# Two transformer-style layers with differential attention, retention, cross-attention, recurrence and FFNs

A Trainium2 kernel in Tile, and a series of changes to it. Each change is traced through the code, then its result is given.

The kernel runs two layers over 256 tokens of width 2048, with the residual held in `xt`. Weights stream by DMA through `wraw`; `push` splits each piece into a rounded part and a remainder, mostly in `whi` and `wlo`, and `half` hands the pieces to `gemm_fm`, `gemm_tm` or `gemm_q`, which accumulate in `psg` and `pss`. `gemm_q` forms the gate and up projections by a seven-product block scheme, chosen per unit by `KINDS`. Attention heads, norms and transposes are generators in `bg`, and each `tick()` inside a GEMM advances them one step, which fixes their place in program order. Activations, operands and scratch share the 54 slots of tag "t" in `tpool`; the framework derives every semaphore and slot release from the order in which the code reads and writes tiles.

## The inputs

The reference program's inputs, by name, type and shape:

~~~text
x: float32 [1, 256, 2048]
mem: float32 [1, 256, 2048]
norm_mix_g: float32 [1, 2048]
w_in: float32 [1, 2048, 6144]
lambda_q1: float32 [1, 128]
lambda_k1: float32 [1, 128]
lambda_q2: float32 [1, 128]
lambda_k2: float32 [1, 128]
da_subln_g: float32 [1, 256]
w_o: float32 [1, 2048, 2048]
norm_x_g: float32 [1, 2048]
norm_mem_g: float32 [1, 2048]
w_xq: float32 [1, 2048, 2048]
w_xk: float32 [1, 2048, 2048]
w_xv: float32 [1, 2048, 2048]
w_xo: float32 [1, 2048, 2048]
norm_ffn_g: float32 [1, 2048]
w_gate: float32 [1, 2048, 5632]
w_up: float32 [1, 2048, 5632]
w_down: float32 [1, 5632, 2048]
norm_f_g: float32 [2048]
norm1_g_2: float32 [1, 2048]
w_in_2: float32 [1, 2048, 4096]
gm_v_g_2: float32 [1, 1024]
gm_v_b_2: float32 [1, 1024]
gm_ws_2: float32 [1, 8, 128, 128]
gm_bs_2: float32 [1, 8, 128]
lru_conv_w_2: float32 [1, 4, 1024]
lru_conv_b_2: float32 [1, 1024]
lru_wa_2: float32 [1, 8, 128, 128]
lru_ba_2: float32 [1, 8, 128]
lru_wx_2: float32 [1, 8, 128, 128]
lru_bx_2: float32 [1, 8, 128]
lru_lambda_2: float32 [1, 1024]
gm_out_g_2: float32 [1, 1024]
lru_out_g_2: float32 [1, 1024]
w_out_2: float32 [1, 2048, 2048]
norm2_g_2: float32 [1, 2048]
ffn_w_up_2: float32 [1, 2048, 12288]
ffn_conv_w_2: float32 [1, 3, 12288]
ffn_conv_b_2: float32 [1, 12288]
ffn_w_down_2: float32 [1, 6144, 2048]
final_g_2: float32 [2048]
~~~

## The kernel

This version passes the check below.

~~~python
import math
from contextlib import ExitStack
import concourse.bass as bass
import concourse.tile as tile
from concourse import mybir
from concourse._compat import with_exitstack
F32 = mybir.dt.float32
F32R = mybir.dt.float32r
I32 = mybir.dt.int32
AF = mybir.ActivationFunctionType
ALU = mybir.AluOpType
AX = mybir.AxisListType
PSUM = bass.MemoryType.PSUM
P = 128
S = 256
D = 2048
KT = D // P
EPS = 1e-6
LN_EPS = 1e-5
LOOKAHEAD = 4
PARTS = [(0, 4), (4, 8), (8, 11)]
KINDS = "NSNSNSNN"
TAIL = 5
_COLS = [
    ("norm_mix_g", 16), ("norm_x_g", 16), ("norm_mem_g", 16), ("norm_ffn_g", 16),
    ("norm_f_g", 16), ("norm1_g_2", 16), ("norm2_g_2", 16), ("final_g_2", 16),
    ("da_subln_g", 2), ("lru_conv_w_2", 32), ("lru_conv_b_2", 8), ("lru_ba_2", 8),
    ("lru_bx_2", 8), ("lru_lambda_2", 8), ("gm_out_g_2", 8), ("lru_out_g_2", 8),
    ("ffn_conv_w_2", 288), ("ffn_conv_b_2", 96),
    ("gm_bs_2", 8),
    ("lambda_q1", 1), ("lambda_q2", 1), ("lambda_k1", 1), ("lambda_k2", 1),
]
_OFF = {}
_n = 0
for _name, _w in _COLS:
    _OFF[_name] = _n
    _n += _w
NPAR = _n
@with_exitstack
def tile_kernel(ctx, tc, x, xT, mem, memT, par, alibi, rdecay, ident_d, bc_rows, gm_wsT,
                lru_wa, lru_wx, w_in_f, w_in_t, w_o, w_xq, w_xk, w_xv, w_xo, w_gu, w_down,
                w_in2_f, w_in2_t, w_out2, w_up2, w_down2, out):
    nc = tc.nc
    V, A, T, G = nc.vector, nc.scalar, nc.tensor, nc.gpsimd
    cpool = ctx.enter_context(tc.tile_pool(name="cpool", bufs=1))
    wraw = ctx.enter_context(tc.tile_pool(name="wraw", bufs=3))
    wsum = ctx.enter_context(tc.tile_pool(name="wsum", bufs=2))
    whi = ctx.enter_context(tc.tile_pool(name="whi", bufs=5))
    wlo = ctx.enter_context(tc.tile_pool(name="wlo", bufs=5))
    tpool = ctx.enter_context(tc.tile_pool(name="tpool", bufs=54))
    spool = ctx.enter_context(tc.tile_pool(name="spool", bufs=8))
    psg = ctx.enter_context(tc.tile_pool(name="psg", bufs=4, space=PSUM))
    pss = ctx.enter_context(tc.tile_pool(name="pss", bufs=4, space=PSUM))
    cnt = [0]
    def nm(s):
        cnt[0] += 1
        return f"{s}_{cnt[0]}"
    def ft():
        return tpool.tile([P, 2, S], F32, tag="t", name=nm("f"))
    def rt():
        return tpool.tile([P, 2, S], F32R, tag="t", name=nm("r"))
    def flat(f):
        return f.rearrange("p a b -> p (a b)")
    class Pair:
        def __init__(self, joined):
            self.t = [rt(), rt()]
            self.joined = joined
        def hi(self, k):
            return self.t[k][:, 0, :] if self.joined else self.t[0][:, k, :]
        def lo(self, k):
            return self.t[k][:, 1, :] if self.joined else self.t[1][:, k, :]
        def both(self, k):
            return flat(self.t[k])
        def fill(self, src, gcols=None):
            if gcols is None and not self.joined:
                split(self.t[0], self.t[1], src)
            else:
                for k in range(2):
                    split(self.hi(k), self.lo(k), src[:, k, :], None if gcols is None else gcols[k])
            return self
    class Quad:
        def __init__(self, kind, src, gcols=None):
            f = ft()
            for k in range(2):
                if gcols is not None:
                    A.activation(f[:, k, :], src[:, k, :], AF.Identity, scale=gcols[k])
            if gcols is None:
                A.copy(f, src)
            self.raw = [rt(), rt()]
            split(self.raw[0], self.raw[1], f)
            A1, A2 = f[:, :, 0:P], f[:, :, P:]
            e = ft()
            if kind == "N":
                x = rt()
                V.tensor_tensor(e[:, :, 0:P], A1, A2, ALU.subtract)
                split(x[:, :, 0:P], x[:, :, P:], e[:, :, 0:P])
                self.x = [x[:, :, 0:P], x[:, :, P:]]
            else:
                b = e.rearrange("p a (b n) -> p (a b) n", b=2)
                V.tensor_tensor(b[:, 0, :], A2[:, 0, :], A2[:, 1, :], ALU.add)
                V.tensor_tensor(b[:, 2, :], A2[:, 0, :], A1[:, 0, :], ALU.subtract)
                V.tensor_tensor(b[:, 1, :], A1[:, 0, :], b[:, 0, :], ALU.subtract)
                V.tensor_tensor(b[:, 3, :], A1[:, 1, :], b[:, 1, :], ALU.add)
                x = [rt(), rt()]
                split(x[0], x[1], e)
                self.x = [t.rearrange("p a (b n) -> p (a b) n", b=2) for t in x]
        def blk(self, k, t):
            return [r[:, k, t * P:(t + 1) * P] for r in self.raw]
        def diff(self, k):
            return [r[:, k, :] for r in self.x]
        def sums(self, i):
            return [r[:, i, :] for r in self.x]
    def st(n=2):
        return spool.tile([P, 8], F32, tag="s", name=nm("s"), bufs=32)[:, :n]
    def gps():
        return psg.tile([P, 512], F32, tag="g", name=nm("pg"))
    def sps():
        return pss.tile([P, 512], F32, tag="p", name=nm("pp"))
    pr = cpool.tile([P, NPAR], F32, name="pr")
    xt = cpool.tile([P, 2, D], F32, name="xt")
    ident = cpool.tile([P, P], F32, name="ident")
    ones = cpool.tile([P, P], F32, name="ones")
    nc.sync.dma_start(out=pr[:, 0:16], in_=par[:, 0:16])
    mhalf = cpool.tile([P, 2], F32, name="mhalf")
    V.memset(ones, 1.0)
    V.memset(mhalf, -0.5)
    A.activation(st(1), mhalf[:, 0:1], AF.Square)
    def col(name, i=0):
        o = _OFF[name] + i
        return pr[:, o:o + 1]
    def cols(name, i, n):
        o = _OFF[name] + i
        return pr[:, o:o + n]
    def split(hi, lo, src, gcol=None):
        if gcol is None:
            A.copy(hi, src)
            V.tensor_tensor(lo, src, hi.bitcast(F32), ALU.subtract)
        else:
            A.activation(hi, src, AF.Identity, scale=gcol)
            V.scalar_tensor_tensor(lo, src, gcol, hi.bitcast(F32), ALU.mult, ALU.subtract)
    def xpose_split(src, c, gcols=None, joined=False, quad=None):
        pt = sps().rearrange("p (k s) -> p k s", k=2)
        for k in range(2):
            for t in range(2):
                T.transpose(pt[:, k, t * P:(t + 1) * P], src[t][:, c + k * P:c + (k + 1) * P], ident)
        if quad is not None:
            return Quad(quad, pt, gcols)
        return Pair(joined).fill(pt, gcols)
    def mm3(out, lh, rh, start, stop):
        T.matmul(out, lhsT=lh[0], rhs=rh[0], start=start, stop=False)
        T.matmul(out, lhsT=lh[0], rhs=rh[1], start=False, stop=False)
        T.matmul(out, lhsT=lh[1], rhs=rh[0], start=False, stop=stop)
    def rsqrt(v, n):
        y = st(n)
        G.tensor_tensor(y, v, mhalf[:, :n], ALU.pow)
        return y
    class Sq:
        def __init__(self, pieces):
            self.n = pieces
            self.acc = spool.tile([P, 2, 8], F32, tag="sq", name=nm("sq"), bufs=8)[:, :, :pieces]
        def add(self, t, i, ap):
            junk = spool.tile([P, 512], F32, tag="junk", name=nm("junk"), bufs=1)[:, :ap.shape[-1]]
            A.activation(junk, ap, AF.Square, accum_out=self.acc[:, t, i:i + 1])
        def mean(self, n):
            v = st()
            V.tensor_reduce(v, self.acc, AX.X, ALU.add)
            return v
        def rstd(self, n, eps=EPS):
            v = self.mean(n)
            V.tensor_scalar(v, v, 1.0 / n, eps, ALU.mult, ALU.add)
            return rsqrt(v, 2)
    def rows(c):
        d = flat(ft())[:, 0:S]
        for t in range(2):
            V.tensor_scalar(d[:, t * P:(t + 1) * P], ident, c[:, t:t + 1], None, ALU.mult)
        ps = sps()
        T.matmul(ps[:, 0:S], lhsT=ones, rhs=d, start=True, stop=True)
        r = spool.tile([P, S], F32, tag="rows", name=nm("rows"), bufs=3)
        A.copy(r, ps[:, 0:S])
        return r
    def bc2(r):
        return r.unsqueeze(1).to_broadcast([P, 2, S])
    seq = [(w_in_f, 0, u) for u in range(2)]
    for i in range(2):
        seq += [(w_in_f, g, u) for g in (2 * i, 2 * i + 1, 4 + 2 * i, 5 + 2 * i) for u in range(2)
                if g > 0]
        seq += [(w_in_t, i, u) for u in range(4)]
    seq += [(w_in_f, g, u) for g in range(8, 12) for u in range(2)]
    seq += [(w_in_t, g, u) for g in range(2, 6) for u in range(4)]
    seq += [(w_o, g, u) for g in range(4) for u in range(4)]
    seq += [(w_xk, g, u) for g in range(8) for u in range(2)]
    seq += [(w_xv, g, u) for g in range(4) for u in range(4)]
    seq += [(w_xq, g, u) for g in range(8) for u in range(2)]
    seq += [(w_xo, g, u) for g in range(4) for u in range(4)]
    for g0, g1 in PARTS:
        seq += [(w_gu, g, u) for g in range(g0, g1) for u in range(8)]
        seq += [(w_down, g, u) for g in range(4) for u in range(g0, g1)]
    seq += [(w_in2_t, 2 + g, u) for g in range(2) for u in range(4)]
    seq += [(w_in2_f, 4 + g, u) for g in range(4) for u in range(2)]
    seq += [(w_in2_f, g, u) for g in range(4) for u in range(2)]
    seq += [(w_in2_t, g, u) for g in range(2) for u in range(4)]
    seq += [(w_out2, g, u) for g in range(4) for u in range(4)]
    for i in range(2):
        seq += [(w_up2, g + o, u) for g in range(12 * i, 12 * i + 12) for o in (0, 24) for u in range(2)]
        seq += [(w_down2, g, u) for g in range(4) for u in range(6 * i, 6 * i + 6)]
    feed = []
    pos = [0, 0]
    def kind(w, u):
        return KINDS[u] if w is w_gu else "N"
    pieces = [(w, g, u, i) for w, g, u in seq for i in ((0, 1) if kind(w, u) == "N" else "acbd")]
    raws, last, sums = [], [None], {}
    def fetch():
        w, g, u = seq[pos[0]]
        raw = wraw.tile([P, 2048], F32, tag="w", name=nm("w"))
        n = 2 if pos[0] == 0 else 1
        for i in range(n):
            c = slice(2048 // n * i, 2048 // n * (i + 1))
            last[0] = nc.sync.dma_start(out=raw[:, c], in_=w[g, u][:, c])
        raws.append(raw)
        pos[0] += 1
    def push():
        w, g, u, i = pieces[pos[1]]
        if not raws:
            fetch()
        raw = raws[0]
        if i in (1, "d"):
            raws.pop(0)
        pos[1] += 1
        if pos[1] > len(pieces) - TAIL:
            hi, lo = [flat(rt()) for _ in range(2)], [flat(rt()) for _ in range(2)]
            for k in range(2):
                split(hi[k], lo[k], raw[:, 1024 * i + 512 * k:1024 * i + 512 * k + 512])
        else:
            if i == "c":
                hi, lo = flat(rt()), flat(rt())
            else:
                hi = whi.tile([P, 1024], F32R, tag="h", name=nm("wh"))
                lo = wlo.tile([P, 1024], F32R, tag="l", name=nm("wl"))
            b = raw.rearrange("p (b n) -> p b n", n=512)
            if i == "a":
                sums["b"] = wsum.tile([P, 2, 512], F32, tag="t", name=nm("wt"))
                V.tensor_tensor(sums["b"], b[:, 3:4, :].to_broadcast([P, 2, 512]), b[:, 0:3:2, :], ALU.subtract)
            if i == "c":
                d = sums["d"] = wsum.tile([P, 2, 512], F32, tag="t", name=nm("wt"))
                V.tensor_tensor(d[:, 0, :], sums["b"][:, 0, :], b[:, 2, :], ALU.subtract)
                V.tensor_tensor(d[:, 1, :], d[:, 0, :], b[:, 1, :], ALU.add)
            if i in ("b", "d"):
                src = sums.pop(i).rearrange("p b n -> p (b n)")
            else:
                src = raw[:, {0: slice(0, 1024), 1: slice(1024, 2048), "a": slice(0, 1024),
                              "c": slice(1024, 1536)}[i]]
            split(hi, lo, src)
        feed.append((w, g, u, i, hi, lo))
    def half(w, g, u, i, n):
        while pos[1] < len(pieces) and len(feed) < 1 + LOOKAHEAD:
            push()
        w_, g_, u_, i_, hi, lo = feed.pop(0)
        assert w_ is w and (g_, u_, i_) == (g, u, i)
        if isinstance(hi, list):
            return hi, lo
        return [[t[:, k * n:(k + 1) * n] for k in range(t.shape[-1] // n)] for t in (hi, lo)]
    bg = []
    def tick():
        for g in list(bg):
            try:
                next(g)
            except StopIteration:
                bg.remove(g)
    def spawn(gen, delay=0):
        def late():
            for _ in range(delay):
                yield
            yield from gen
        bg.append(late())
    def need(lst, i):
        while lst[i] is None:
            assert bg
            tick()
        return lst[i]
    def gemm_fm(wap, g, acts):
        ps = [gps(), gps()]
        nu = len(acts) // 4
        for u in range(nu):
            for h in range(2):
                hi, lo = half(wap, g, u, h, 256)
                ops = [need(acts, 4 * u + 2 * h + k // 2) for k in range(4)]
                begin, end = u == 0 and h == 0, u == nu - 1 and h == 1
                def full(m, k, stop):
                    T.matmul(ps[m], lhsT=hi[k][:, m * P:(m + 1) * P], rhs=ops[k].both(k % 2),
                             start=begin and k == 0, stop=stop, skip_group_check=True)
                def low(m, k):
                    T.matmul(ps[m][:, S:], lhsT=lo[k][:, m * P:(m + 1) * P], rhs=ops[k].hi(k % 2),
                             start=False, stop=False, skip_group_check=True)
                for m in range(2):
                    wide_first = begin or (m == 0 and not end)
                    if wide_first:
                        for k in range(4):
                            full(m, k, False)
                    for k in range(4):
                        low(m, k)
                    if not wide_first:
                        for k in range(4):
                            full(m, k, end and k == 3)
                tick()
        return ps
    def gemm_tm(wap, g, acts, k0=0, ps=None, tail=0):
        if ps is None:
            ps = [gps(), gps()]
        nu = len(acts) // 2
        later = []
        for u in range(nu):
            for h in range(2):
                hi, lo = half(wap, g, k0 + u, h, 512)
                a = need(acts, 2 * u + h)
                def part(t, u=u, h=h, hi=hi, lo=lo, a=a):
                    tsl = slice(t * P, (t + 1) * P)
                    for k in range(2):
                        mm3(ps[t], (a.hi(k)[:, tsl], a.lo(k)[:, tsl]), (hi[k], lo[k]),
                            u == 0 and h == 0 and k == 0, u == nu - 1 and h == 1 and k == 1)
                part(0)
                if 2 * u + h < 2 * nu - tail:
                    part(1)
                else:
                    later.append(part)
                tick()
        if tail:
            return lambda: [f(1) for f in later]
        return ps
    def gemm_q(wap, g, acts, sums_done):
        M = [None] * 8
        n = len(acts)
        ks = [kind(wap, u) for u in range(n)]
        total = {m: sum(1 if k == "S" else 2 if m in (2, 3, 4, 5) else 0 for k in ks) for m in range(1, 8)}
        done = [0] * 8
        def prod(m, a, b):
            if M[m] is None:
                M[m] = gps() if m in (2, 3, 4, 5) else sps()
            done[m] += 1
            mm3(M[m], a, b, done[m] == 1, done[m] == total[m])
        for u in range(n):
            a = need(acts, u)
            if ks[u] == "N":
                plan = [(0, [(2, 0, 0, 0), (2, 0, 1, 1), (4, 1, 0, 0), (4, 1, 1, 1)]),
                        (1, [(5, 1, 1, 0), (5, 1, 0, 1), (3, "D", 1, 0), (3, "D", 0, 1)])]
                for i, ops in plan:
                    hi, lo = half(wap, g, u, i, 512)
                    for m, t, k, b in ops:
                        prod(m, a.diff(k) if t == "D" else a.blk(k, t), (hi[b], lo[b]))
                    tick()
            else:
                plan = [("a", [(1, a.blk(0, 0), 0), (2, a.blk(1, 0), 1)]),
                        ("c", [(3, a.sums(3), 0)]),
                        ("b", [(5, a.sums(0), 0), (7, a.sums(2), 1)]),
                        ("d", [(6, a.sums(1), 0), (4, a.blk(1, 1), 1)])]
                for i, ops in plan:
                    hi, lo = half(wap, g, u, i, 512)
                    for m, x, b in ops:
                        prod(m, x, (hi[b], lo[b]))
                    if i in "cd":
                        tick()
            if "S" not in ks[u + 1:]:
                sums_done(M)
        return M
    def evac_fm(ps, r):
        f = ft()
        for m in range(2):
            A.copy(f[:, m, :], ps[m][:, S:])
            V.tensor_tensor(f[:, m, :], ps[m][:, 0:S], f[:, m, :], ALU.add)
        V.tensor_tensor(f, f, bc2(need(r, 0)), ALU.mult)
        return f
    def evac_tm(ps, c, func=AF.Identity):
        res = []
        for t in range(2):
            f = flat(ft())
            A.activation(f, ps[t], func, scale=need(c, 0)[:, t:t + 1])
            res.append(f)
        return res
    def evac_split(ps, c):
        res = []
        for t in range(2):
            hi, lo = flat(rt()), flat(rt())
            split(hi, lo, ps[t], need(c, 0)[:, t:t + 1])
            res.append((hi, lo))
        return res
    def xs(t, g):
        return xt[:, t, 512 * g:512 * g + 512]
    xrow = [xt[:, 0, :], xt[:, 1, :]]
    def add_x(ps, g):
        for t in range(2):
            V.tensor_tensor(xs(t, g), xs(t, g), ps[t], ALU.add)
    def operands(g, acts, gcols, kinds=None):
        for p in range(2):
            c = 4 * g + 2 * p
            acts[2 * g + p] = xpose_split(xrow, P * c, [gcols[:, c + j:c + j + 1] for j in range(2)], True,
                                          None if kinds is None else kinds[2 * g + p])
            yield
    def next_in(g, acts, sq, gcols, after=None, kinds=None):
        if acts is not None:
            for _ in operands(g, acts, gcols, kinds):
                pass
        for t in range(2):
            sq.add(t, g, xs(t, g))
        if after is not None:
            after(g)
        yield
    def stats(sq, rc, rr=None):
        rc[0] = sq.rstd(D)
        if rr is not None:
            yield
            rr[0] = rows(rc[0])
        yield
    def load(src, p):
        f = ft()
        nc.sync.dma_start(out=f, in_=src[:, 2 * p:2 * p + 2, :])
        return f
    def load_split(f, gname, p, sq):
        a = Pair(True).fill(f, [col(gname, 2 * p + j) for j in range(2)])
        s = ft()
        A.activation(s, f, AF.Square)
        if sq:
            G.tensor_tensor(sq[0], sq[0], s, ALU.add)
        else:
            sq.append(s)
        return a
    def col_stats(sq, n):
        tot = sps()
        for t in range(2):
            for j in range(2):
                T.matmul(tot[:, t:t + 1], lhsT=sq[:, j, t * P:(t + 1) * P],
                         rhs=ones[:, 0:1], start=(j == 0), stop=(j == 1))
        v = st()
        V.tensor_scalar(v, tot[:, 0:2], 1.0 / n, EPS, ALU.mult, ALU.add)
        return rsqrt(v, 2)
    fs, h_a, sq1 = [], [None] * 8, []
    def x_gen():
        n = 0
        for step in "LWLLSWLLS,SWLLS,SLS,SS":
            if step == "L":
                fs.append(load(xT, len(fs)))
            elif step == "W":
                fetch()
            elif step == "S":
                h_a[n] = load_split(fs[n], "norm_mix_g", n, sq1)
                n += 1
            else:
                yield
    spawn(x_gen())
    tick()
    nc.sync.dma_start(out=ident, in_=ident_d)
    nc.sync.dma_start(out=pr[:, 16:], in_=par[:, 16:])
    def big(src):
        a = [ft(), ft()]
        for i in range(2):
            nc.sync.dma_start(out=a[i], in_=src[:, 2 * i:2 * i + 2, :])
        return a
    ps_q = gemm_fm(w_in_f, 0, h_a)
    al = big(alibi)
    rs1c = [col_stats(sq1[0], D)]
    rs1 = [rows(rs1c[0])]
    lam_init = 0.8 - 0.6 * math.exp(-0.3 * 0)
    neglam = cpool.tile([P, 1], F32, name="neglam")
    gda = cpool.tile([P, 2], F32, name="gda")
    def lambda_gen():
        lp = st()
        V.tensor_tensor(lp, cols("lambda_q1", 0, 2), cols("lambda_k1", 0, 2), ALU.mult)
        V.tensor_scalar(gda, cols("da_subln_g", 0, 2), 1.0 - lam_init, None, ALU.mult)
        yield
        lps = sps()
        T.matmul(lps[:, 0:2], lhsT=ones, rhs=lp, start=True, stop=True)
        le = st()
        A.activation(le, lps[:, 0:2], AF.Exp)
        yield
        V.scalar_tensor_tensor(neglam, le[:, 0:1], -1.0, le[:, 1:2], ALU.mult, ALU.add)
        V.tensor_scalar(neglam, neglam, -lam_init, None, ALU.add)
        yield
    def av_stage(pT, v, off):
        po = sps().rearrange("p (t e) -> p t e", t=2)
        es = slice(off, off + 256)
        mm3(po[:, 0, :], parts(pT, slice(0, P)), parts(v[0], es), True, True)
        mm3(po[:, 1, :], parts(pT, slice(P, 2 * P)), parts(v[0], es), True, False)
        mm3(po[:, 1, :], parts(pT, slice(2 * P, 3 * P)), parts(v[1], es), False, True)
        sq = Sq(1)
        for t in range(2):
            sq.add(t, 0, po[:, t, :])
        vv = st()
        V.tensor_scalar(vv, sq.acc[:, :, 0], 1.0 / 256, EPS, ALU.mult, ALU.add)
        rr = rsqrt(vv, 2)
        o = ft()
        for t in range(2):
            A.activation(o[:, t, :], po[:, t, :], AF.Identity, scale=rr[:, t:t + 1])
        return o
    def parts(pair, sl):
        return [w[:, sl] for w in pair]
    def split_new(src):
        hi, lo = (flat(rt())[:, :src.shape[-1]] for _ in range(2))
        split(hi, lo, src)
        return hi, lo
    mixed = [None] * 8
    def diff_head(h, q, k, v):
        scs, sms = [], []
        for qt in range(2):
            nk = P * (qt + 1)
            ps = sps()[:, 0:2 * nk].rearrange("p (c k) -> p c k", c=2)
            for c in range(2):
                mm3(ps[:, c, :], parts((q.hi(c), q.lo(c)), slice(qt * P, (qt + 1) * P)),
                    parts((k.hi(c), k.lo(c)), slice(0, nk)), True, True)
            sc = ft()[:, :, 0:nk]
            V.scalar_tensor_tensor(sc, ps, P ** -0.5,
                                   al[h // 2][:, h % 2, S - nk:S].unsqueeze(1).to_broadcast([P, 2, nk]),
                                   ALU.mult, ALU.add)
            mx = st()
            V.tensor_reduce(mx, sc, AX.X, ALU.max, negate=True)
            sm = st()
            for c in range(2):
                A.activation(sc[:, c, :], sc[:, c, :], AF.Exp, bias=mx[:, c:c + 1],
                             accum_out=sm[:, c:c + 1])
            scs.append(sc)
            sms.append(sm)
            yield
        for sc, sm in zip(scs, sms):
            rc = st()
            V.reciprocal(rc, sm)
            V.tensor_tensor(rc[:, 1:2], rc[:, 1:2], neglam, ALU.mult)
            V.tensor_scalar(sc[:, 0, :], sc[:, 0, :], rc[:, 0:1], None, ALU.mult)
            V.scalar_tensor_tensor(sc[:, 0, :], sc[:, 1, :], rc[:, 1:2], sc[:, 0, :],
                                   ALU.mult, ALU.add)
        yield
        pT_ps = sps()
        for qt in range(2):
            for kt in range(qt + 1):
                T.transpose(pT_ps[:, (qt + kt) * P:(qt + kt + 1) * P],
                            scs[qt][:, 0, kt * P:(kt + 1) * P], ident)
        pT = split_new(pT_ps[:, 0:3 * P])
        yield
        o = av_stage(pT, v, (h % 2) * 256)
        yield
        yield
        yield
        mixed[h] = xpose_split([o[:, 0, :], o[:, 1, :]], 0, [gda[:, 0:1], gda[:, 1:2]])
        yield
    spawn(lambda_gen())
    for i in range(2):
        q, k = [None] * 2, [None] * 2
        for j in range(2):
            q[j] = Pair(False).fill(evac_fm(ps_q if i + j == 0 else gemm_fm(w_in_f, 2 * i + j, h_a), rs1))
        for j in range(2):
            k[j] = Pair(False).fill(evac_fm(gemm_fm(w_in_f, 4 + 2 * i + j, h_a), rs1))
        v = evac_split(gemm_tm(w_in_t, i, h_a), rs1c)
        for j in range(2):
            spawn(diff_head(2 * i + j, q[j], k[j], v), 3 * j)
    rp, ro = [None] * 4, [None] * 4
    def ret_scores(h, q, k):
        ps = sps()
        mm3(ps[:, 0:S], parts(k, slice(0, P)), q, True, True)
        mm3(ps[:, S:S + P], parts(k, slice(P, S)), parts(q, slice(P, S)), True, True)
        f = flat(ft())[:, 0:3 * P]
        V.tensor_tensor(f[:, 0:S], ps[:, 0:S], rd[h // 2][:, h % 2, :], ALU.mult)
        V.tensor_tensor(f[:, S:S + P], ps[:, S:S + P], rd[h // 2][:, h % 2, 0:P], ALU.mult)
        pT = split_new(f)
        rp[h] = pT
        yield
    def ret_av(h, v):
        ro[h] = av_stage(rp[h], v, (h % 2) * 256)
        yield
    def ret_gate(h, sr):
        for t in range(2):
            V.tensor_tensor(ro[h][:, t, :], ro[h][:, t, :], sr[t][:, 256 * (h % 2):256 * (h % 2) + 256],
                            ALU.mult)
        yield
        mixed[4 + h] = xpose_split([ro[h][:, 0, :], ro[h][:, 1, :]], 0)
        yield
    rq = [Pair(False).fill(evac_fm(gemm_fm(w_in_f, 8 + j, h_a), rs1)) for j in range(2)]
    rk = [None] * 2
    for j in range(2):
        rk[j] = Pair(False).fill(evac_fm(gemm_fm(w_in_f, 10 + j, h_a), rs1))
        if j == 0:
            rd = big(rdecay)
        for i in range(2):
            spawn(ret_scores(2 * j + i, (rq[j].hi(i), rq[j].lo(i)), (rk[j].hi(i), rk[j].lo(i))), i)
    for i in range(2):
        v = evac_split(gemm_tm(w_in_t, 2 + i, h_a), rs1c)
        for j in range(2):
            spawn(ret_av(2 * i + j, v), 2 * j)
    with tc.issue_after(last[0].ins):
        for t in range(2):
            nc.sync.dma_start(out=xt[:, t, :], in_=x[t])
    for i in range(2):
        sr = evac_tm(gemm_tm(w_in_t, 4 + i, h_a), rs1c, AF.Silu)
        for j in range(2):
            spawn(ret_gate(2 * i + j, sr), j)
    hm_a, sqm = [None] * 8, []
    rsmc, rsm = [None], [None]
    def mem_gen():
        fm = [load(memT, p) for p in range(2)]
        yield
        yield
        for p in range(KT // 2):
            hm_a[p] = load_split(fm[p], "norm_mem_g", p, sqm)
            if p + 2 < KT // 2:
                fm.append(load(memT, p + 2))
            yield
        yield
        yield
        rsmc[0] = col_stats(sqm[0], D)
        yield
        rsm[0] = rows(rsmc[0])
        yield
    spawn(mem_gen(), 2)
    sqx = Sq(4)
    hx_a = [None] * 8
    rsxc, rsx = [None], [None]
    for g in range(4):
        add_x(gemm_tm(w_o, g, mixed), g)
        spawn(next_in(g, None, sqx, None), 1)
    def chain(gens):
        for g in gens:
            yield from g
    xk = []
    for g in range(8):
        ps = gemm_fm(w_xk, g, hm_a)
        if g == 1:
            spawn(stats(sqx, rsxc, rsx))
        xk.append(Pair(False).fill(evac_fm(ps, rsm)))
    xv = []
    for g in range(4):
        if g == 3:
            spawn(chain([operands(i, hx_a, cols("norm_x_g", 0, 16)) for i in range(4)]))
        xv.append(evac_split(gemm_tm(w_xv, g, hm_a), rsmc))
    xo = [None] * 8
    def x_head(g, q, k, v):
        ps = sps().rearrange("p (t k) -> p t k", t=2)
        for t in range(2):
            for m in range(4):
                a, b = q[m // 2], k[m // 2]
                mm3(ps[:, t, :], parts((a.hi(m % 2), a.lo(m % 2)), slice(t * P, (t + 1) * P)),
                    (b.hi(m % 2), b.lo(m % 2)), m == 0, m == 3)
        mx = st()
        V.tensor_reduce(mx, ps, AX.X, ALU.max)
        V.tensor_scalar(mx, mx, -(512 ** -0.5), None, ALU.mult)
        sm = st()
        e = ft()
        for t in range(2):
            A.activation(e[:, t, :], ps[:, t, :], AF.Exp, bias=mx[:, t:t + 1], scale=512 ** -0.5,
                         accum_out=sm[:, t:t + 1])
        yield
        rc = st()
        V.reciprocal(rc, sm)
        for t in range(2):
            V.tensor_scalar(e[:, t, :], e[:, t, :], rc[:, t:t + 1], None, ALU.mult)
        yield
        pt = sps().rearrange("p (k q) -> p k q", k=2)
        for kt in range(2):
            for t in range(2):
                T.transpose(pt[:, kt, t * P:(t + 1) * P], e[:, t, kt * P:(kt + 1) * P], ident)
        pT = Pair(False).fill(pt)
        yield
        for mp in range(2):
            po = sps().rearrange("p (m q) -> p m q", m=2)
            for m in range(2):
                c = (2 * mp + m) * P
                for kt in range(2):
                    mm3(po[:, m, :], parts(v[kt], slice(c, c + P)), (pT.hi(kt), pT.lo(kt)),
                        kt == 0, kt == 1)
            xo[2 * g + mp] = Pair(False).fill(po)
            yield
    for g in range(4):
        xq = [Pair(False).fill(evac_fm(gemm_fm(w_xq, 2 * g + j, hx_a), rsx)) for j in range(2)]
        spawn(x_head(g, xq, xk[2 * g:2 * g + 2], xv[g]), 1)
    sqf = Sq(4)
    hf_a = [None] * 8
    rsf = [None]
    for g in range(4):
        add_x(gemm_tm(w_xo, g, xo), g)
        spawn(next_in(g, hf_a, sqf, cols("norm_ffn_g", 0, 16), None, KINDS), 1)
    gg = cpool.tile([P, 16], F32, name="gg")
    V.tensor_tensor(gg, cols("norm_f_g", 0, 16), cols("norm1_g_2", 0, 16), ALU.mult)
    sq_f, sq_1 = Sq(4), Sq(4)
    h2_a = [None] * 8
    def ffn_pairs(s, acts, i):
        for p in range(2):
            acts[i + p] = xpose_split(s, 256 * p)
            yield
    def second_norm(g):
        gf = flat(ft())
        nc.sync.dma_start(out=gf, in_=bc_rows[g].partition_broadcast(P))
        for t in range(2):
            V.tensor_tensor(xs(t, g), xs(t, g), gf, ALU.mult)
            sq_1.add(t, g, xs(t, g))
    for g0, g1 in PARTS:
        acts = [None] * (2 * (g1 - g0))
        for g in range(g0, g1):
            m, u2, u3 = flat(ft()), flat(ft()), flat(ft())
            def early(M):
                A.copy(m, M[1])
                V.tensor_tensor(u2, M[6], m, ALU.add)
                V.tensor_tensor(u3, M[7], u2, ALU.add)
            M = gemm_q(w_gu, g, hf_a, early)
            if g == 0:
                rsf[0] = sqf.rstd(D)
            r = [rsf[0][:, t:t + 1] for t in range(2)]
            s = [flat(ft()), flat(ft())]
            V.tensor_tensor(s[0], M[2], m, ALU.add)
            A.activation(s[0], s[0], AF.Silu, scale=r[0])
            V.tensor_tensor(s[1], M[4], u3, ALU.add)
            A.activation(s[1], s[1], AF.Silu, scale=r[1])
            V.tensor_tensor(u2, M[5], u2, ALU.add)
            V.tensor_tensor(u3, M[5], u3, ALU.add)
            V.tensor_tensor(u2, M[3], u2, ALU.add)
            V.scalar_tensor_tensor(s[0], u2, r[0], s[0], ALU.mult, ALU.mult)
            V.scalar_tensor_tensor(s[1], u3, r[1], s[1], ALU.mult, ALU.mult)
            spawn(ffn_pairs(s, acts, 2 * (g - g0)))
        for g in range(4):
            add_x(gemm_tm(w_down, g, acts, g0), g)
            if g1 == PARTS[-1][1]:
                spawn(next_in(g, h2_a, sq_f, gg, second_norm), 1)
    def tok(ins):
        tc.stamp_issue_order_token(ins.ins, "tables")
        return ins
    rfc, r1c, r1r = [None], [None], [None]
    def x_norms():
        rfc[0] = sq_f.rstd(D)
        v1 = st()
        V.tensor_tensor(v1, rfc[0], rfc[0], ALU.mult)
        V.tensor_tensor(v1, v1, sq_1.mean(D), ALU.mult)
        V.tensor_scalar(v1, v1, 1.0 / D, EPS, ALU.mult, ALU.add)
        r = rsqrt(v1, 2)
        V.tensor_tensor(r, r, rfc[0], ALU.mult)
        r1c[0] = r
        yield
        r1r[0] = rows(r)
        yield
        for t in range(2):
            V.tensor_scalar(xt[:, t, :], xt[:, t, :], rfc[0][:, t:t + 1], None, ALU.mult)
            yield
    c8 = cpool.tile([P, 2, 8], F32, name="c8")
    def softplus():
        lam = cols("lru_lambda_2", 0, 8)
        nl, ea, s_, q_, pz = st(8), st(8), st(8), st(8), st(8)
        V.tensor_scalar(nl, lam, -1.0, None, ALU.mult)
        V.tensor_tensor(ea, lam, nl, ALU.min)
        A.activation(ea, ea, AF.Exp)
        V.tensor_scalar(s_, ea, 2.0, None, ALU.add)
        V.reciprocal(s_, s_)
        V.tensor_tensor(s_, s_, ea, ALU.mult)
        V.tensor_tensor(q_, s_, s_, ALU.mult)
        V.memset(pz, 1.0 / 19)
        for n in range(17, 0, -2):
            V.tensor_tensor(pz, pz, q_, ALU.mult)
            V.tensor_scalar(pz, pz, 1.0 / n, None, ALU.add)
        V.scalar_tensor_tensor(pz, pz, 2.0, s_, ALU.mult, ALU.mult)
        V.tensor_scalar(nl, nl, 0.0, None, ALU.max)
        V.tensor_tensor(pz, pz, nl, ALU.add)
        V.tensor_scalar(c8[:, 0, :], pz, 8.0, None, ALU.mult)
        V.tensor_scalar(c8[:, 1, :], pz, -8.0, None, ALU.mult)
        yield
    vg = [[None, None], [None, None]]
    s1 = [st(), st()]
    gvg, gvb = [], []
    def v_norm(t):
        nmu = st(1)
        V.tensor_scalar(nmu, s1[t][:, 0:1], s1[t][:, 1:2], -1.0 / 1024, ALU.add, ALU.mult)
        s2 = st()
        for g in range(2):
            V.tensor_scalar(vg[t][g], vg[t][g], nmu, None, ALU.add)
            junk = spool.tile([P, 512], F32, tag="junk", name=nm("junk"), bufs=1)
            A.activation(junk, vg[t][g], AF.Square, accum_out=s2[:, g:g + 1])
        yield
        vv = st(1)
        V.tensor_tensor(vv, s2[:, 0:1], s2[:, 1:2], ALU.add)
        V.tensor_scalar(vv, vv, 1.0 / 1024, LN_EPS, ALU.mult, ALU.add)
        rr = rsqrt(vv, 1)
        yield
        for g in range(2):
            V.scalar_tensor_tensor(vg[t][g], vg[t][g], rr, gvg[g], ALU.mult, ALU.mult)
            V.tensor_tensor(vg[t][g], vg[t][g], gvb[g], ALU.add)
            yield
        for g in range(2):
            ps = sps()
            for h in range(4):
                hs = slice(h * P, (h + 1) * P)
                T.matmul(ps[:, hs], lhsT=ws[g][:, hs], rhs=vg[t][g][:, hs], start=True, stop=True)
            for h in range(4):
                hs = slice(h * P, (h + 1) * P)
                V.tensor_scalar(vg[t][g][:, hs], ps[:, hs], col("gm_bs_2", 4 * g + h), None, ALU.add)
            yield
    ws = [flat(f) for f in big(gm_wsT)]
    for f in ws:
        f3 = f.rearrange("p (h t) -> p h t", t=P)
        G.affine_select(out=f3, in_=f3, pattern=[[0, 4], [1, P]], compare_op=ALU.is_ge, fill=0.0,
                        base=0, channel_multiplier=-1)
    spawn(softplus())
    for g in range(2):
        ps = gemm_tm(w_in2_t, 2 + g, h2_a)
        if g == 0:
            spawn(x_norms())
            tick()
        for t in range(2):
            f = flat(ft())
            tok(A.activation(f, ps[t], AF.Gelu_apprx_tanh, scale=r1c[0][:, t:t + 1],
                             accum_out=s1[t][:, g:g + 1]))
            vg[t][g] = f
    for g in range(2):
        for o, lst in ((8, gvg), (10, gvb)):
            f = flat(ft())
            nc.sync.dma_start(out=f, in_=bc_rows[o + g].partition_broadcast(P))
            lst.append(f)
    for t in range(2):
        spawn(v_norm(t), 2 * t)
    wa, wx = big(lru_wa), big(lru_wx)
    rl, il, hl = [None] * 4, [None] * 4, [None] * 4
    def lru_in(p, z):
        y = ft()
        for j in range(2):
            c = 2 * p + j
            A.activation(y[:, j, :], z[:, j, :], AF.Identity, scale=col("lru_conv_w_2", 24 + c),
                         bias=col("lru_conv_b_2", c))
            for d in range(1, 4):
                V.scalar_tensor_tensor(y[:, j, d:], z[:, j, :S - d],
                                       col("lru_conv_w_2", 8 * (3 - d) + c), y[:, j, d:],
                                       ALU.mult, ALU.add)
        yield
        yield
        r_, i_ = ft(), ft()
        for j in range(2):
            h = 2 * p + j
            hs = slice((h % 4) * P, (h % 4 + 1) * P)
            ps = sps()
            T.matmul(ps[:, 0:S], lhsT=flat(wa[h // 4])[:, hs], rhs=y[:, j, :], start=True, stop=True)
            T.matmul(ps[:, S:2 * S], lhsT=flat(wx[h // 4])[:, hs], rhs=y[:, j, :], start=True, stop=True)
            tok(A.activation(r_[:, j, :], ps[:, 0:S], AF.Sigmoid, bias=col("lru_ba_2", h)))
            tok(A.activation(i_[:, j, :], ps[:, S:2 * S], AF.Sigmoid, bias=col("lru_bx_2", h)))
        yield
        V.tensor_tensor(i_, i_, y, ALU.mult)
        rl[p] = r_
        il[p] = i_
        yield
    def lru_scan():
        for p in range(4):
            t_ = ft()
            for j in range(2):
                h = 2 * p + j
                tok(A.activation(t_[:, j, :], need(rl, p)[:, j, :], AF.Tanh, scale=c8[:, 0, h:h + 1]))
                tok(A.activation(rl[p][:, j, :], rl[p][:, j, :], AF.Exp, scale=c8[:, 1, h:h + 1]))
            yield
            d_ = ft()
            V.tensor_tensor(d_, rl[p], rl[p], ALU.mult)
            V.scalar_tensor_tensor(t_, d_, 1.0, t_, ALU.add, ALU.mult)
            hl[p] = t_
            yield
        for p in range(4):
            tok(A.activation(hl[p], hl[p], AF.Sqrt))
        yield
        for p in range(4):
            V.tensor_tensor(il[p], il[p], hl[p], ALU.mult)
            for j in range(2):
                V.tensor_tensor_scan(hl[p][:, j, :], rl[p][:, j, :], il[p][:, j, :], 0.0, ALU.mult, ALU.add)
            yield
    for p in range(4):
        z = evac_fm(gemm_fm(w_in2_f, 4 + p, h2_a), r1r)
        spawn(lru_in(p, z))
    y_a = [None] * 8
    gl = []
    def lru_out():
        yield from lru_scan()
        while len(gl) < 4:
            yield
        acc = ft()
        for p in range(4):
            V.tensor_tensor(hl[p], hl[p], gl[p], ALU.mult)
            if p == 0:
                A.activation(acc, hl[p], AF.Square)
            else:
                A.activation(gl[p], hl[p], AF.Square)
                V.tensor_tensor(acc, acc, gl[p], ALU.add)
            yield
        yl = col_stats(acc, 1024)
        yield
        yr = rows(yl)
        yield
        for p in range(4):
            V.tensor_tensor(hl[p], hl[p], bc2(yr), ALU.mult)
            y_a[p] = Pair(False).fill(hl[p], [col("lru_out_g_2", 2 * p + j) for j in range(2)])
            yield
    spawn(lru_out(), 6)
    zs = []
    for p in range(4):
        zs.append(evac_fm(gemm_fm(w_in2_f, p, h2_a), r1r))
    for u in zs:
        tok(A.activation(u, u, AF.Gelu_apprx_tanh))
        gl.append(u)
    sqg = Sq(2)
    yg = [[None, None], [None, None]]
    def mix_gen(g, u):
        for t in range(2):
            V.tensor_tensor(u[t], u[t], vg[t][g], ALU.mult)
            sqg.add(t, g, u[t])
            yg[g][t] = u[t]
        if g == 1:
            rgc = sqg.rstd(1024)
            yield
            for g_ in range(2):
                for t in range(2):
                    V.tensor_scalar(yg[g_][t], yg[g_][t], rgc[:, t:t + 1], None, ALU.mult)
                for p in range(2):
                    y_a[4 + 2 * g_ + p] = xpose_split(
                        yg[g_], 256 * p, [col("gm_out_g_2", 4 * g_ + 2 * p + j) for j in range(2)])
        yield
    for g in range(2):
        ps = gemm_tm(w_in2_t, g, h2_a)
        u = []
        for t in range(2):
            f = flat(ft())
            tok(A.activation(f, ps[t], AF.Gelu_apprx_tanh, scale=r1c[0][:, t:t + 1]))
            u.append(f)
        spawn(mix_gen(g, u))
        tick()
    sq3 = Sq(4)
    h3_a = [None] * 8
    r3c, r3 = [None], [None]
    for g in range(4):
        add_x(gemm_tm(w_out2, g, y_a), g)
        spawn(next_in(g, h3_a, sq3, cols("norm2_g_2", 0, 16)), 1)
    def conv3(z, c0):
        y = ft()
        for j in range(2):
            c = c0 + j
            A.activation(y[:, j, :], z[:, j, :], AF.Identity, scale=col("ffn_conv_w_2", 192 + c),
                         bias=col("ffn_conv_b_2", c))
            for d in range(1, 3):
                V.scalar_tensor_tensor(y[:, j, d:], z[:, j, :S - d], col("ffn_conv_w_2", 96 * (2 - d) + c),
                                       y[:, j, d:], ALU.mult, ALU.add)
        return y
    sq_o = Sq(4)
    for hf in range(2):
        acts = []
        for g in range(12 * hf, 12 * hf + 12):
            ps = gemm_fm(w_up2, g, h3_a)
            if g == 0:
                spawn(stats(sq3, r3c, r3))
            gate = conv3(evac_fm(ps, r3), 2 * g)
            A.activation(gate, gate, AF.Gelu_apprx_tanh)
            val = conv3(evac_fm(gemm_fm(w_up2, 24 + g, h3_a), r3), 48 + 2 * g)
            V.tensor_tensor(gate, gate, val, ALU.mult)
            acts.append(Pair(False).fill(gate))
        if hf == 0:
            for g in range(4):
                add_x(gemm_tm(w_down2, g, acts), g)
    gf = []
    for g in range(4):
        f = flat(ft())
        nc.sync.dma_start(out=f, in_=bc_rows[4 + g].partition_broadcast(P))
        gf.append(f)
    for g in range(3):
        add_x(gemm_tm(w_down2, g, acts, 6), g)
        for t in range(2):
            sq_o.add(t, g, xs(t, g))
            V.tensor_tensor(xs(t, g), xs(t, g), gf[g], ALU.mult)
    ps = [sps(), sps()]
    second = gemm_tm(w_down2, 3, acts, 6, ps, TAIL)
    for t in range(2):
        if t == 1:
            second()
        V.tensor_tensor(xs(t, 3), xs(t, 3), ps[t], ALU.add)
        sq_o.add(t, 3, xs(t, 3))
        rc = st(1)
        V.tensor_reduce(rc, sq_o.acc[:, t, :], AX.X, ALU.add)
        V.tensor_scalar(rc, rc, 1.0 / D, EPS, ALU.mult, ALU.add)
        rc = rsqrt(rc, 1)
        for g in range(4):
            if g == 3:
                V.scalar_tensor_tensor(xs(t, g), xs(t, g), rc, gf[g], ALU.mult, ALU.mult)
            elif g == 1:
                V.tensor_scalar(xs(t, g), xs(t, g), rc, None, ALU.mult)
            else:
                A.activation(xs(t, g), xs(t, g), AF.Identity, scale=rc)
            nc.sync.dma_start(out=out[t][:, 512 * g:512 * g + 512], in_=xs(t, g))
def _shape_constants():
    import numpy as np
    p = np.arange(P, dtype=np.float64)[:, None]
    al = np.zeros((P, 4, S), np.float32)
    rd = np.zeros((P, 4, S), np.float32)
    j = np.arange(S, dtype=np.float64)[None, :]
    for h in range(4):
        slope = 2.0 ** (-8.0 * (h + 1) / 4)
        dist = P + p - j
        al[:, h, :] = np.where(dist >= 0, -slope * dist, -1e30)
        lg = float(np.float32(np.log(1.0 - 2.0 ** (-5.0 - h))))
        rd[:, h, :] = np.where(j >= p, np.exp(lg * np.maximum(j - p, 0)) * 128 ** -0.5, 0.0)
    return al, rd, np.eye(P, dtype=np.float32)
def kernel(**inputs):
    import numpy as np
    import concourse.bacc as _bacc
    from concourse.bass_utils import run_bass_kernel_spmd as _run
    inp = {k: np.asarray(v) for k, v in inputs.items()}
    def fmaj(a):
        return np.ascontiguousarray(a.T.reshape(-1, P, a.shape[0]).transpose(1, 0, 2))
    def wtile(w, n):
        K, N = w.shape
        kts = 2048 // n
        b = w.reshape(K // (P * kts), kts, P, N // n, n).transpose(3, 0, 2, 1, 4)
        return np.ascontiguousarray(b).reshape(N // n, K // (P * kts), P, 2048)
    def wquad(a, b):
        def blocks(w):
            return w.reshape(-1, 2, P, w.shape[1] // 512, 512).transpose(3, 0, 2, 1, 4)
        a, b = blocks(a), blocks(b)
        q = np.concatenate([a, b[:, :, :, ::-1]], axis=3)
        return np.ascontiguousarray(q).reshape(q.shape[0], q.shape[1], P, 2048)
    par = np.concatenate(
        [inp[n].reshape(-1, P).T.reshape(P, w) for n, w in _COLS], axis=1)
    al, rd, eye = _shape_constants()
    w1 = inp["w_in"][0]
    w2 = inp["w_in_2"][0]
    arrays = {
        "x": inp["x"].reshape(2, P, D),
        "xT": fmaj(inp["x"][0]),
        "mem": inp["mem"].reshape(2, P, D),
        "memT": fmaj(inp["mem"][0]),
        "par": np.ascontiguousarray(par),
        "alibi": al,
        "rdecay": rd,
        "ident": eye,
        "bc_rows": np.concatenate([inp[n].reshape(-1, 512) for n in
                                   ("norm_f_g", "final_g_2", "gm_v_g_2", "gm_v_b_2")], axis=0),
        "gm_wsT": np.ascontiguousarray(inp["gm_ws_2"][0].transpose(2, 0, 1)).reshape(P, 4, S),
        "lru_wa": np.ascontiguousarray(inp["lru_wa_2"][0].transpose(1, 0, 2)).reshape(P, 4, S),
        "lru_wx": np.ascontiguousarray(inp["lru_wx_2"][0].transpose(1, 0, 2)).reshape(P, 4, S),
        "w_in_f": wtile(np.concatenate([w1[:, 0:2048], w1[:, 3072:4096]], axis=1), 256),
        "w_in_t": wtile(np.concatenate([w1[:, 2048:3072], w1[:, 4096:6144]], axis=1), 512),
        "w_o": wtile(inp["w_o"][0], 512),
        "w_xq": wtile(inp["w_xq"][0], 256),
        "w_xk": wtile(inp["w_xk"][0], 256),
        "w_xv": wtile(inp["w_xv"][0], 512),
        "w_xo": wtile(inp["w_xo"][0], 512),
        "w_gu": wquad(inp["w_gate"][0], inp["w_up"][0]),
        "w_down": wtile(inp["w_down"][0], 512),
        "w_in2_f": wtile(w2[:, 2048:4096], 256),
        "w_in2_t": wtile(w2[:, 0:2048], 512),
        "w_out2": wtile(np.concatenate([inp["w_out_2"][0][1024:], inp["w_out_2"][0][:1024]], axis=0), 512),
        "w_up2": wtile(inp["ffn_w_up_2"][0], 256),
        "w_down2": wtile(inp["ffn_w_down_2"][0], 512),
    }
    nc = _bacc.Bacc("TRN2", target_bir_lowering=False, num_devices=1)
    feed, args = {}, []
    for n, a in arrays.items():
        feed[f"in_{n}_dram"] = a
        args.append(nc.dram_tensor(f"in_{n}_dram", a.shape, mybir.dt.from_np(a.dtype), kind="ExternalInput").ap())
    args.append(nc.dram_tensor("out_0_dram", (2, P, D), F32, kind="ExternalOutput").ap())
    with tile.TileContext(nc, schedule_with_timeline_sim=True) as tc:
        tile_kernel(tc, *args)
    r = _run(nc, [feed], core_ids=[0])
    return np.asarray(r.results[0]["out_0_dram"]).reshape(1, S, D)
~~~

## The check

Each version is built for the chip and then run in the instruction-level simulator with its race detector on. The run must end, and the outputs must be finite and agree with the reference within bounds. A version can fail by a data race (a PSUM bank conflict among them), a semaphore race, a deadlock, NaN or inf, wrong values, a read of memory that it has not written, or a refusal by the build. The simulator fills memory that was never written with NaN and refuses most reads of bytes that still belong to an earlier tile. Tile gives a tile its slot at its first write; tiles of one tag take their slots in the order in which the code first writes them, while other ready work may be reordered; a deadlock over slots is found when the kernel is built.

## Change 1, to the kernel above

~~~diff
--- before.py
+++ after.py
@@ -358,8 +358,8 @@
                         prod(m, x, (hi[b], lo[b]))
                     if i in "cd":
                         tick()
-            if "S" not in ks[u + 1:]:
-                sums_done(M)
+                if "S" not in ks[u + 1:]:
+                    sums_done(M)
         return M
     def evac_fm(ps, r):
         f = ft()
~~~

The call to `sums_done(M)` in `gemm_q`, with its `"S" not in ks[u + 1:]` test, moves from the end of every `u` iteration into the `else` branch that handles "S" units. Two things are to be checked: whether `early` still runs once `M[1]`, `M[6]` and `M[7]` have received all their products, and whether `m`, `u2` and `u3` hold the intended sums when the code after `gemm_q` reads them.

`KINDS` is `"NSNSNSNN"`, so the "S" units of `w_gu` are 1, 3 and 5. The test `"S" not in ks[u + 1:]` is false at 1 and 3 and true at 5, where `ks[6:]` holds two "N". The moved `if` stands at the level of `for i, ops in plan:`, so it is reached after pieces "a", "c", "b" and "d". The "N" plan names only products 2, 4, 5 and 3, and `total` is 3 for products 1, 6 and 7, one per "S" unit. Piece "d" of unit 5 issues the last product into `M[6]`, so `early` meets three complete accumulators.

`early` now writes `m`, `u2` and `u3` once per group. The earlier code repeated it at units 6 and 7, but those units add only to `M[2]` through `M[5]`, so the repeats recomputed equal sums. The lines after `gemm_q` find `M[1]`, `M[6]` plus that, and `M[7]` plus both. The three `pss` slots have their last read at unit 5, so they are held no longer than they were.

Verdict: it passes the check.

Result: the version passed the check.

## Change 2, to the kernel above

~~~diff
--- before.py
+++ after.py
@@ -45,9 +45,9 @@
     cpool = ctx.enter_context(tc.tile_pool(name="cpool", bufs=1))
     wraw = ctx.enter_context(tc.tile_pool(name="wraw", bufs=3))
     wsum = ctx.enter_context(tc.tile_pool(name="wsum", bufs=2))
-    whi = ctx.enter_context(tc.tile_pool(name="whi", bufs=5))
-    wlo = ctx.enter_context(tc.tile_pool(name="wlo", bufs=5))
-    tpool = ctx.enter_context(tc.tile_pool(name="tpool", bufs=54))
+    whi = ctx.enter_context(tc.tile_pool(name="whi", bufs=6))
+    wlo = ctx.enter_context(tc.tile_pool(name="wlo", bufs=6))
+    tpool = ctx.enter_context(tc.tile_pool(name="tpool", bufs=50))
     spool = ctx.enter_context(tc.tile_pool(name="spool", bufs=8))
     psg = ctx.enter_context(tc.tile_pool(name="psg", bufs=4, space=PSUM))
     pss = ctx.enter_context(tc.tile_pool(name="pss", bufs=4, space=PSUM))
~~~

The pools `whi` and `wlo` go from five buffers to six each, and `tpool` goes from 54 buffers to 50. Two things are to be checked: whether 50 slots of tag "t" cover every stretch of the code without a tile waiting on a release that can only come after it, and whether the resized pools together still fit in an SBUF partition.

Before `w_xq` starts, tag "t" holds `xk` as eight `Pair`s (16 tiles), `xv` as four groups of two `(hi, lo)` pairs (16) and `hx_a` as eight `Pair`s (16). That is 48 of 50 slots. For the first `xq`, `evac_fm` writes `f` into slot 49, and `A.copy(hi, src)` fills slot 50. Then `V.tensor_tensor(lo, src, hi.bitcast(F32), ALU.subtract)` needs a 51st.

That subtraction itself reads `f` and `hi`, so neither is released before it. `xk` and `xv` are released by the `x_head` generators, and the first one's scores read this `lo`. `hx_a` stays until the eighth `w_xq` group. The second and third groups fill the four `psg` slots; their `evac_fm` needs a "t" tile first written after `lo`, so the fourth group gets no accumulator. The circle is closed and the build deadlocks.

In bytes the pools fit: four fewer tiles of 2048 bytes return 8192, and two more of 4096 take 8192, leaving the total unchanged.

Verdict: it deadlocks.

Result: the version deadlocked.

~~~text
DeadlockException: Deadlock detected!
Tile r_926_4896 (needed by I-4990, InstTensorTensor from kernel.py::137) is waiting for a slot of tag 't' of pool 'tpool' (bufs=50); all of that tag's slots are held by f_939_4983, r_684_3529, r_685_3530, r_699_3625, r_700_3626, r_719_3733, r_720_3734, r_734_3829, r_735_3830, r_749_3925, r_750_3926, r_764_4021, r_765_4022, r_779_4117, r_780_4118, r_794_4213, r_795_4214, r_819_4361, r_820_4362, r_821_4365, r_822_4366, r_845_4507, r_846_4508, r_847_4511, r_848_4512, r_871_4653, r_872_4654, r_873_4657, r_874_4658, r_881_4686, r_882_4687, r_886_4713, r_887_4714, r_892_4742, r_893_4743, r_897_4769, [cut]
[cut]
~~~

## Change 3, on top of change 1

~~~diff
--- before.py
+++ after.py
@@ -711,7 +711,7 @@
             spawn(ffn_pairs(s, acts, 2 * (g - g0)))
         for g in range(4):
             add_x(gemm_tm(w_down, g, acts, g0), g)
-            if g1 == PARTS[-1][1]:
+            if g0 > 0:
                 spawn(next_in(g, h2_a, sq_f, gg, second_norm), 1)
     def tok(ins):
         tc.stamp_issue_order_token(ins.ins, "tables")
~~~

The condition for spawning `next_in` after each `w_down` group changes from `g1 == PARTS[-1][1]` to `g0 > 0`. Two things are to be checked: whether every `next_in` reads `xs(t, g)` only after the last `w_down` product has been added to it, and whether `second_norm` multiplies each `xs(t, g)` by its `bc_rows` row exactly once.

`PARTS` gives `g0` the values 0, 4 and 8, so `g0 > 0` holds in two parts, where the version it starts from spawned only in the last. Each `add_x(gemm_tm(w_down, g, acts, g0), g)` adds just units `g0` to `g1 - 1`. With delay 1, the second part's `next_in` runs on the second tick after its spawn: inside the next `w_down` group, or for `g` = 3 inside the third part's first `gemm_q`. It therefore reads `xs(t, g)` before units 8, 9 and 10 are added.

The third part writes `h2_a` and the `sq_f` columns again, but `second_norm` changes `xs(t, g)` in place. It runs twice per group, eight calls in all, each multiplying by `bc_rows[g]`, a row of `norm_f_g`. With r the residual after two parts and p the third part's product, the result is (r·gf + p)·gf instead of (r + p)·gf. The second `h2_a` is also built from r·gf + p. `xt` carries this error through the second layer to `out`.

Verdict: it gives wrong values.

Result: the version gave wrong values.

~~~text
output 0 (1, 256, 2048): relative error 2.474e-02 (under 2e-2 is asked for); farthest at (0, 209, 1295): 1.301828145980835 for 1.4489864110946655
~~~
